# A change to a kernel

A Trainium2 kernel in raw Bass. Each change is traced through the code before it is run; then its result is given, and at the end why.

## The inputs

From the reference program:

~~~python
D_MODEL = 1024
BATCH = 1
SEQ = 512
DEPTH = 2
GRID_W = 64
CTX_LEN = 256
NORM_EPS = 1e-6
HEAD_DIM = D_MODEL // 16
GLA_HEADS = 4
GLA_DV = HEAD_DIM
GLA_DK = HEAD_DIM // 2
GLA_GATE_RANK = 16
GLA_TAU = 16.0
GLA_CHUNK = 64
NAT_HEADS = 4
NAT_DH = HEAD_DIM
NAT_WIN_R = 8
NAT_WIN_C = 16
DIFF_HEADS = 4
DIFF_DH = HEAD_DIM
Q_BLOCK = 128
ROPE_BASE = 10000.0
PEER_HEADS = 8
PEER_NKEYS = 128
PEER_EXPERTS = PEER_NKEYS * PEER_NKEYS
PEER_QDIM = 128
PEER_HALF = PEER_QDIM // 2
PEER_TOPK = 16
PEER_TOKEN_BLOCK = 128
GLA_WIDTH = GLA_HEADS * GLA_DV
NAT_WIDTH = NAT_HEADS * NAT_DH
DIFF_WIDTH = DIFF_HEADS * 2 * DIFF_DH
MIX_WIDTH = GLA_WIDTH + NAT_WIDTH + DIFF_WIDTH
PROJ_SIZES = (GLA_HEADS * GLA_DK, GLA_HEADS * GLA_DK, GLA_WIDTH, GLA_WIDTH, GLA_GATE_RANK, GLA_GATE_RANK,
              NAT_WIDTH, NAT_WIDTH, NAT_WIDTH, DIFF_WIDTH, DIFF_WIDTH, DIFF_WIDTH)
PROJ_WIDTH = sum(PROJ_SIZES)
kernel_name = "hybrid_gla_natten_diffattn_peer_dit"
def setup_inputs(seed: int = 0) -> dict:
    key = jax.random.key(seed)
    ks = jax.random.split(key, 21)
    D = D_MODEL
    def nrm(k, shape, s):
        return jax.random.normal(k, shape, jnp.float32) * s
    return {
        "x": nrm(ks[0], (BATCH, SEQ, D), 1.0),
        "c": nrm(ks[1], (BATCH, D), 1.0),
        "ctx": nrm(ks[2], (BATCH, CTX_LEN, D), 1.0),
        "c_ctx": nrm(ks[3], (D,), 1.0),
        "ada_w": nrm(ks[4], (DEPTH, D, 6 * D), 0.5 * D ** -0.5),
        "ada_b": nrm(ks[5], (DEPTH, 6 * D), 0.01),
        "norm1_g": 1.0 + nrm(ks[6], (DEPTH, D), 0.02),
        "norm2_g": 1.0 + nrm(ks[7], (DEPTH, D), 0.02),
        "w_in": nrm(ks[8], (DEPTH, D, PROJ_WIDTH), D ** -0.5),
        "gla_gate_up": nrm(ks[9], (DEPTH, 2, GLA_GATE_RANK, GLA_HEADS * GLA_DK), GLA_GATE_RANK ** -0.5),
        "gla_gate_b": 1.0 + nrm(ks[10], (DEPTH, 2, GLA_HEADS * GLA_DK), 0.1),
        "gla_norm_g": 1.0 + nrm(ks[11], (DEPTH, GLA_WIDTH), 0.02),
        "nat_rpb": nrm(ks[12], (DEPTH, NAT_HEADS, 2 * NAT_WIN_R - 1, 2 * NAT_WIN_C - 1), 0.1),
        "diff_lambda": nrm(ks[13], (DEPTH, 4, DIFF_DH), 0.1),
        "diff_norm_g": 1.0 + nrm(ks[14], (DEPTH, DIFF_WIDTH), 0.02),
        "w_out": nrm(ks[15], (DEPTH, MIX_WIDTH, D), MIX_WIDTH ** -0.5),
        "peer_wq": nrm(ks[16], (DEPTH, D, PEER_HEADS * PEER_QDIM), D ** -0.5),
        "peer_subkeys": nrm(ks[17], (DEPTH, 2, PEER_NKEYS, PEER_HALF), PEER_HALF ** -0.5),
        "peer_u": nrm(ks[18], (DEPTH, PEER_EXPERTS, D), D ** -0.5),
        "peer_v": nrm(ks[19], (DEPTH, PEER_EXPERTS, D), PEER_HEADS ** -0.5),
        "final_g": 1.0 + nrm(ks[20], (D,), 0.02),
    }
def setup_inputs(seed=0):
    import zlib
    import numpy as np
    out = dict(_drawn_inputs(seed))
    spreads = {}
    factors = {'ada_b': 3.184,
     'norm1_g': 5.821,
     'norm2_g': 15.387,
     'gla_gate_b': 5.074,
     'gla_norm_g': 8.0,
     'nat_rpb': 8.0,
     'diff_lambda': 5.866,
     'diff_norm_g': 37.867,
     'final_g': 8.747}
    for name, (base, spread) in spreads.items():
        noise = np.random.default_rng([zlib.crc32(name.encode()), seed]).standard_normal(out[name].shape)
        drawn = base * np.exp(spread * noise) if base else spread * noise
        out[name] = jnp.asarray(drawn.astype(out[name].dtype))
    for name, factor in factors.items():
        out[name] = (out[name] * factor).astype(out[name].dtype)
    return out
~~~

## The kernel

This version passes the check below. Parts that the changes do not touch are left out, as marked.

~~~python
from contextlib import ExitStack
from math import exp as _exp
import numpy as np
import concourse.bass as bass
from concourse import mybir
ALU = mybir.AluOpType
ACT = mybir.ActivationFunctionType
F32 = mybir.dt.float32
U8 = mybir.dt.uint8
U32 = mybir.dt.uint32
AX_X = mybir.AxisListType.X
P = 128
D = 1024
KD = D // P
# ... lines 15 to 31 left out
PH, TOPK, NKEYS = 8, 16, 128
SLOTS = PH * TOPK
EXPERTS = NKEYS * NKEYS
RING = 8
NEG = -3.0e38
# ... lines 37 to 42 left out
    for a, pos in enumerate((t // GRID_W, t % GRID_W)):
# ... lines 44 to 58 left out
    iota = np.broadcast_to(np.arange(16, dtype=np.float32), (P, 16))
# ... lines 60 to 63 left out
class Stage:
    def __init__(self, nc, name):
        self.nc, self.name, self.sems, self.gathers, self.stack = nc, name, [], [], ExitStack()
    def sem(self, name):
        s = self.stack.enter_context(self.nc.semaphore(f"{self.name}_{name}"))
        self.sems.append(s)
        return s
    def sb(self, name, shape, dt=F32):
        return self.stack.enter_context(self.nc.sbuf_tensor(f"{self.name}_{name}", shape, dt))
    def ps(self, name, shape):
        return self.stack.enter_context(self.nc.psum_tensor(f"{self.name}_{name}", shape, F32))
    def __enter__(self):
        return self
    def __exit__(self, *e):
        if e[0] is None:
            with self.nc.Block() as block:
                @block.sync
                def _(sp):
                    for s in self.sems:
                        sp.sem_clear(s)
                if self.gathers:
                    @block.gpsimd
                    def _(pool):
                        pool.dma_reset()
# ... lines 88 to 100 stand in the diff
    return bass.AP(ap.tensor, ap.offset, [[0, n]] + [list(x) for x in ap.ap][-1:])
class Model:
    pass
def setup(nc, m):
    NC, RINGW = 12, 4
    with Stage(nc, "setup") as st:
        w = st.sb("ada", [P, RINGW, KD, 512])
        cond = st.sb("cond", [2 * KD, P])
        silu_rows = st.sb("silurows", [2 * KD, P])
        rows = st.sb("rows", [2, NC * 512])
        pad = st.sb("pad", [DEPTH * HEADS * 15, P])
        acc = st.ps("acc", [P, 4, 512])
        tr = st.ps("tr", [P, 512])
        consts, conds, biases, rpb = st.sem("consts"), st.sem("conds"), st.sem("biases"), st.sem("rpb")
        ada = [st.sem(f"ada{i}") for i in range(RINGW)]
        silu_ready, used, added = st.sem("silu"), st.sem("used"), st.sem("added")
# ... lines 117 to 173 left out
def norm_modulate(nc, m, l, gain, which, t0, HT, st, block, ht, rows_of, H=None, after=None, squares=True):
# ... lines 175 to 178 left out
    tr = st.ps("htr", [P, 2, 2, 512])
    rows, ssq, mean, root, inv = (st.sem(x) for x in ("mod_rows", "ssq", "mean", "root", "inv"))
    coef, hs, hb, trs, shifts = (st.sem(x) for x in ("coef", "hscaled", "h", "htr", "shifts"))
    ev0, ev1 = ht
    tiles = list(range(t0, NT))
# ... lines 184 to 259 left out
        acc = st.ps("acc", [P, BANKS, 512])
# ... lines 261 to 314 left out
        def sb(name, shape, dt=F32):
            return ctx.enter_context(nc.sbuf_tensor(name, shape, dt))
        m.X = sb("X", [P, NT, D])
        m.silu = sb("silu", [P, 2, KD])
# ... lines 319 to 321 left out
        m.ident = m.small[:, 0:P]
        m.block = m.small[:, P:P + 256]
        m.window = m.small[:, P + 256:P + 256 + GRID_W]
        m.iota = m.small[:, P + 256 + GRID_W:SMALL]
        m.ug = [ctx.enter_context(nc.semaphore(f"u_rows{i}")) for i in range(RING)]
        m.vg = [ctx.enter_context(nc.semaphore(f"v_rows{i}")) for i in range(RING)]
# ... lines 328 to 354 left out
def bcast(ap, at, n):
    dims = [list(x) for x in ap.ap]
    return bass.AP(ap.tensor, ap.offset, dims[:at] + [[0, n]] + dims[at:])
def stretch(ap, n):
    dims = [list(x) for x in ap.ap]
    assert dims[-1][1] == 1
    return bass.AP(ap.tensor, ap.offset, dims[:-1] + [[0, n]])
# ... lines 362 to 364 left out
    orders = [[0, 1, 2, 3, 4, 5], [1, 0, 5, 4, 3, 2]]
    with ExitStack() as ctx:
        def sb(name, shape):
            return ctx.enter_context(nc.sbuf_tensor(f"gla{l}_{name}", shape, F32))
        QT, KT = sb("QT", [P, TOK]), sb("KT", [P, TOK])
        B = sb("B", [P, 2, NT, P + 1])
        QW = sb("QW", [P, 2, TOK])
        S = sb("S", [P, 2, NT, 256])
        gla_gates(nc, m, l, PR, QT, KT, B, QW, S, orders)
        gla_scores(nc, m, l, t0, PR, Y, QT, KT, B, QW, S, orders)
def gla_gates(nc, m, l, PR, QT, KT, B, QW, S, orders):
    with Stage(nc, f"gates{l}") as st:
# ... lines 377 to 381 left out
        U = st.sb("U", [P, 2, 256])
        tr = st.ps("tr", [P, 2, 512])
        Z = st.ps("Z", [P, 2, 1024])
        acc = st.ps("acc", [P, 2, 512])
        small, btr, bready, trs, qk, evq, evk, evg, zs = (st.sem(x) for x in (
            "small", "btr", "bready", "trs", "qk", "evq", "evk", "evg", "zs"))
        lns, expd, expw, gs, minz, kw, ktr, kn, us, upd, chain, aux, args = (st.sem(x) for x in (
            "lns", "expd", "expw", "gs", "minz", "kw", "ktr", "kn", "us", "upd", "chain", "aux", "args"))
        zbs = st.sem("zbs")
        steps = [(d, n) for n in range(NT - 1) for d in range(2)]
        with nc.Block() as block:
# ... lines 393 to 433 left out
            def _(act):
# ... lines 435 to 451 left out
                    nc.scalar.activation(e3, first, ACT.Exp, scale=1.0 / TAU).then_inc(expw, 1)
                    nc.scalar.activation(g3, second, ACT.Exp, scale=1.0 / TAU).then_inc(expw, 1)
                    nc.scalar.activation(tot[:, d], B[:, d, :, P], ACT.Exp, scale=1.0 / TAU).then_inc(expd, 1)
                for i, (d, n) in enumerate(steps):
                    act.wait_ge(ktr, i + 1)
# ... lines 457 to 463 stand in the diff
                dve.wait_ge(btr, 1)
                nc.vector.tensor_copy(bcol[:], acc[:, 0, 0:2]).then_inc(bready, 1)
                for t in range(NT):
                    dve.wait_ge(trs, t + 1)
                    nc.vector.tensor_scalar(QT[:, t * P:(t + 1) * P], tr[:, t % 2, 0:P], 32 ** -0.5, None, ALU.mult).then_inc(evq, 1)
                    nc.vector.tensor_copy(GT[:, :, t * P:(t + 1) * P], tr[0:16, t % 2, 2 * P:4 * P].rearrange(
                        "p (d n) -> p d n", d=2)).then_inc(evg, 1)
                dve.wait_ge(bready, 1)
                for d in range(2):
                    dve.wait_ge(zs, d + 1)
                    nc.vector.tensor_scalar(g[:, d], Z[:, d, 0:TOK], bcol[:, d:d + 1], None, ALU.add).then_inc(zbs, 1)
                for d in range(2):
# ... lines 476 to 478 left out
                    for t in range(NT):
                        ins = nc.vector.tensor_tensor_scan(B[:, d, t, 1:P + 1], ones[:], g[:, d, t * P:(t + 1) * P], 0.0,
# ... lines 481 to 500 left out
def gla_scores(nc, m, l, t0, PR, Y, QT, KT, B, QW, S, orders):
    tiles = [(d, t) for d in range(2) for t in range(t0, NT)]
    n_dir = NT - t0
    BANKS = 6
    POOL_HEADS = 2
    with Stage(nc, f"glascore{l}") as st:
        levels = st.sb("levels", [P, NLEV, P])
        masks = st.sb("masks", [P, 2, NLEV, P], U8)
        K = st.sb("K", [P, 3, NLEV - 1, P])
        Q = st.sb("Q", [P, 2, NLEV, HEADS, P])
        A = st.sb("A", [P, 2, HEADS, P])
        sc = st.ps("sc", [P, BANKS, 512])
        O = st.ps("O", [P, 2, 512])
# ... lines 514 to 656 left out
def attention(nc, m, l, PR, Y, kind):
    diff = kind == "diff"
    maps = 2 if diff else 1
    last = l == DEPTH - 1
    CQ = 4 if diff else 2
# ... lines 662 to 670 left out
    with Stage(nc, f"{kind}{l}") as st:
        QT, KT = st.sb("QT", [P, CQ, 2, TOK]), st.sb("KT", [P, CQ, TOK])
        E = st.sb("E", [P, 2, maps, TOK])
        AT = st.sb("AT", [P, 2, TOK])
        stat = st.sb("stat", [P, 3, 16])
        S = st.ps("S", [P, 2, 1024])
        tr = st.ps("tr", [P, 2, 512])
        O = st.ps("O", [P, 2, 512])
        names = ("prep", "evq", "evk", "scores", "negs", "exps", "sums", "chain", "probs", "trs", "eva", "evb", "outs",
                 "oev")
        prep, evq, evk, scores, negs, exps, sums, chain, probs, trs, eva, evb, outs, oev = (st.sem(x) for x in names)
# ... lines 682 to 688 left out
        else:
# ... lines 690 to 697 left out
            g_gains, g_silus, g_chain, g_mean, g_root = (st.sem(x) for x in ("ggains", "gsilus", "gchain", "gmean", "groot"))
            rotary, biases, biased, pchain = st.sem("rotary"), st.sem("biases"), st.sem("biased"), st.sem("pchain")
        with nc.Block() as block:
            @block.sync
            def _(sp):
# ... lines 703 to 709 left out
                for half in range(2):
                    for h in range(HEADS):
                        src = bass.AP(row.tensor, (l * HEADS + h) * 15 * GRID_W * P + GRID_W - 1, [[P - 1, GRID_W], [GRID_W * P, 15], [1, GRID_W]])
                        sp.dma_start(bias[GRID_W * half:GRID_W * half + GRID_W, h, half:half + 15], src).then_inc(biases, 16)
            @block.gpsimd
# ... lines 715 to 721 stand in the diff
                    nc.gpsimd.tensor_tensor(b[:, h], b[:, h], bcast(m.window, 1, 14), ALU.add).then_inc(biased, 1)
                pool.wait_ge(rotary, 16)
                for t in range(CT, NT):
                    cos = bcast(rope[:, t - CT, 0:64], 1, 8)
                    sin = rope[:, t - CT, 64:128].rearrange("p (a h f) -> p a h f", a=2, h=2)
                    for c0 in (DQ, DK):
# ... lines 728 to 730 left out
                        for half in range(2):
                            src = x.rearrange("p (g a h f) -> p g a h f", g=8, a=2, h=2)[:, :, :, 1 - half]
                            dst = r2[:].rearrange("p (g a h f) -> p g a h f", g=8, a=2, h=2)[:, :, :, half]
                            ins = nc.gpsimd.tensor_tensor(dst, src, bcast(sin[:, :, half], 1, 8), ALU.mult)
# ... lines 735 to 737 left out
            def _(pe):
                for t in range(NT):
# ... lines 740 to 742 left out
                    for c in range(CQ):
                        mm = nc.tensor.transpose(S[:, t % 2, 512 + c * P:512 + (c + 1) * P], PR[:, t, k0 + c * P:k0 + (c + 1) * P], m.ident)
                    for c in range(CQ if t >= tq else 0):
                        mm = nc.tensor.transpose(S[:, t % 2, c * P:(c + 1) * P], PR[:, t, q0 + c * P:q0 + (c + 1) * P], m.ident)
# ... lines 747 to 789 left out
            def _(act):
# ... lines 791 to 831 left out
                for u in range(N):
# ... lines 833 to 838 left out
                    nc.scalar.activation(AT[:, u % 2, 0:n], tr[:, 0, 0:n], ACT.Copy).then_inc(eva, 1)
                    if diff and u >= 2:
                        final(u - 2)
                    if not diff and u == SILU_AT:
                        nc.scalar.activation(g_silu[:, tq:NT], PR[:, tq:NT, GR:GR + 256], ACT.Silu).then_inc(g_silus, 1)
                    if not diff and u == ROOT_AT:
                        act.wait_ge(g_mean, 1)
                        nc.scalar.activation(g_stat[:, 2, 0:n_out * HEADS], g_stat[:, 1, 0:n_out * HEADS], ACT.Sqrt).then_inc(g_root, 1)
                if diff:
                    final(N - 2)
# ... lines 849 to 855 stand in the diff
                    dve.wait_ge(prep, t + 1)
                    nc.vector.tensor_copy(KT[:, :, t * P:(t + 1) * P], S[:, t % 2, 512:512 + CQ * P].rearrange(
                        "p (c n) -> p c n", n=P)).then_inc(evk, 1)
                if diff:
                    dve.wait_ge(loads, 16)
                    nc.vector.tensor_tensor_reduce(out=sq[:, 0:64], in0=lam[:, 0], in1=lam[:, 1], scale=1.0, scalar=0.0,
                                                   op0=ALU.mult, op1=ALU.add, accum_out=lamv[:, 0:1])
                    nc.vector.tensor_tensor_reduce(out=sq[:, 64:128], in0=lam[:, 2], in1=lam[:, 3], scale=1.0, scalar=0.0,
                                                   op0=ALU.mult, op1=ALU.add, accum_out=lamv[:, 1:2]).then_inc(lams, 1)
# ... lines 865 to 884 left out
                def combine(u):
# ... lines 886 to 889 left out
                    if diff:
# ... lines 891 to 893 left out
                        nc.vector.scalar_tensor_tensor(out=E[:, s, 0, 0:nk], in0=E[:, s, 1, 0:nk], scalar=stat[:, r, 10:11],
                                                       in1=E[:, s, 0, 0:nk], op0=ALU.mult, op1=ALU.add).then_inc(probs, 1)
                    elif wide[u]:
                        link(nc.vector.tensor_tensor(stat[:, r, 6:7], stat[:, r, 4:5], stat[:, r, 5:6], ALU.add))
                        link(nc.vector.reciprocal(stat[:, r, 8:9], stat[:, r, 6:7]))
                    else:
                        link(nc.vector.reciprocal(stat[:, r, 8:9], stat[:, r, 4:5]))
                def final(u):
                    t, h = units[u]
# ... lines 903 to 909 stand in the diff
                        done(nc.vector.tensor_tensor(g_sq[:, tq:NT], o, o, ALU.mult))
                    elif step == 1:
                        done(nc.vector.tensor_reduce(g_stat[:, 0, 0:n], g_sq[:, tq:NT].rearrange("p t (h v) -> p (t h) v", v=64),
                                                     AX_X, ALU.add))
                    elif step == 2:
                        nc.vector.tensor_scalar(g_stat[:, 1, 0:n], g_stat[:, 0, 0:n], 1.0 / 64, EPS, ALU.mult, ALU.add).then_inc(g_mean, 1)
# ... lines 916 to 949 left out
def out_project(nc, m, l, t0, Y):
    tiles = list(range(t0, NT))
    n = len(tiles) * HEADS
    rstat = m.rstat
    with Stage(nc, f"out{l}") as st:
        w = st.sb("w", [P, KD, D])
        gate = st.sb("gate", [P, 2, D])
        YT = st.sb("YT", [P, KD, TOK])
        part = st.sb("part", [P, 2, 512])
        tr = st.ps("tr", [P, 2, 2, 512])
        acc = st.ps("acc", [P, 4, 512])
        gain, junk = st.sb("gain", [P, 512]), st.sb("junk", [P, D])
        squared = st.sem("squared")
        gains, means, roots, chain, normed = (st.sem(x) for x in ("gains", "means", "roots", "chain", "normed"))
        ws, gates, trs, ev0, ev1, prods, scaled, added = (st.sem(x) for x in (
            "w", "gates", "trs", "ev0", "ev1", "prods", "scaled", "added"))
        with nc.Block() as block:
# ... lines 967 to 973 left out
            def _(pe):
                for i, t in enumerate(tiles):
# ... lines 976 to 978 left out
                    for k in range(KD):
                        if k == KD // 2:
                            pe.wait_ge(normed, i + 1)
                        mm = nc.tensor.transpose(tr[:, i % 2, k // 4, (k % 4) * P:(k % 4 + 1) * P],
# ... lines 983 to 985 left out
                for i, t in enumerate(tiles):
                    pe.wait_ge(ev0, i + 1)
                    pe.wait_ge(ev1, i + 1)
                    for half in range(2):
# ... lines 990 to 992 left out
                        for k in range(KD):
                            mm = nc.tensor.matmul(acc[:, j % 4], YT[:, k, t * P:(t + 1) * P], w[:, k, half * 512:(half + 1) * 512],
# ... lines 995 to 997 left out
            def _(act):
                act.wait_ge(means, 1)
                nc.scalar.activation(rstat[:, 2, 0:n], rstat[:, 1, 0:n], ACT.Sqrt).then_inc(roots, 1)
                for i, t in enumerate(tiles):
                    act.wait_ge(trs, i + 1)
                    nc.scalar.activation(YT[:, 0:4, t * P:(t + 1) * P], tr[:, i % 2, 0].rearrange("p (k n) -> p k n", n=P),
                                         ACT.Copy).then_inc(ev0, 1)
                for i, t in enumerate(tiles):
                    act.wait_ge(added, 2 * i + 2)
                    if i:
                        act.wait_ge(squared, i)
# ... lines 1009 to 1015 stand in the diff
                dve.wait_ge(roots, 1)
                link(nc.vector.reciprocal(rstat[:, 3, 0:n], rstat[:, 2, 0:n]))
                def evacuate(i):
                    t = tiles[i]
                    dve.wait_ge(trs, i + 1)
                    nc.vector.tensor_copy(YT[:, 4:8, t * P:(t + 1) * P],
                                          tr[:, i % 2, 1].rearrange("p (k n) -> p k n", n=P)).then_inc(ev1, 1)
                for i, t in enumerate(tiles):
                    for h in range(HEADS):
                        o = Y[:, t, 512 + h * 128:640 + h * 128]
                        ins = nc.vector.scalar_tensor_tensor(out=o, in0=o, scalar=rstat[:, 3, i * HEADS + h:i * HEADS + h + 1],
# ... lines 1027 to 1048 left out
def finish(nc, m, out):
    with Stage(nc, "finish") as st:
        g, junk, stat, y = st.sb("g", [P, D]), st.sb("junk", [P, D]), st.sb("stat", [P, 4, LT]), st.sb("y", [P, LT, D])
        rows, ssq, mean, root, inv, ys, stored = (st.sem(x) for x in ("rows", "ssq", "mean", "root", "inv", "y", "stored"))
        with nc.Block() as block:
# ... lines 1054 to 1069 left out
            def _(dve):
# ... lines 1071 to 1076 left out
                for t in range(LT):
                    nc.vector.scalar_tensor_tensor(out=y[:, t], in0=m.X[:, CT + t], scalar=stat[:, 3, t:t + 1], in1=g[:],
                                                   op0=ALU.mult, op1=ALU.mult).then_inc(ys, 1)
def peer(nc, m, l, t0):
    with ExitStack() as ctx:
        def sb(name, shape, dt=F32):
            return ctx.enter_context(nc.sbuf_tensor(f"peer{l}_{name}", shape, dt))
        H = sb("H", [P, NT, D])
        QT = sb("QT", [P, PH, TOK])
        sub = sb("sub", [P, NKEYS])
        s = Model()
        s.QT, s.sub, s.H = QT, sub, H
        s.val, s.idx = sb("val", [P, 2, PH, TOPK]), sb("idx", [P, 2, PH, TOPK], U32)
# ... lines 1090 to 1096 stand in the diff
        with nc.sbuf_tensor(f"H2T{l}", [P, KD, TOK], F32) as HT:
            peer_queries(nc, m, l, t0, HT, s)
        s.turned = sb("turned", [P, 2, P], U32)
        s.dots, s.gelu, s.w = sb("dots", [P, 2, SLOTS]), sb("gelu", [P, SLOTS]), sb("w", [P, SLOTS])
        s.U, s.V = sb("U", [P, RING, D]), sb("V", [P, RING, D])
        s.spread = sb("spread", [P, P * 32])
        s.G, s.part_out = sb("G", [P, 2, D]), sb("partout", [P, D])
        if l + 1 < DEPTH:
            s.ada, s.rows = sb("ada", [P, KD, 256]), sb("adarows", [2, 512])
        peer_tiles(nc, m, l, t0, s)
def peer_queries(nc, m, l, t0, HT, s):
    spans = [(t0 * P, t0 * P + 256), (t0 * P + 256, TOK)]
    work = [(h, a, b) for a, b in spans for h in range(PH)]
    SEARCH_AT = [3, 7, 10, 12] if t0 == 0 else [3, 7, 11, 15]
    SOFT_AFTER = 13 if t0 == 0 else 15
    with Stage(nc, f"query{l}") as st:
        w = st.sb("w", [P, KD, D])
        rows = st.sb("rows", [NKEYS, 2, 64])
        scratch = st.sb("scratch", [P, 6, D])
        acc = st.ps("acc", [P, 2, 512])
        ps = st.ps("keys", [P, 2, 512])
        sems = search_sems(st)
        ws = [st.sem("w0"), st.sem("w1")]
        ht = st.sem("ht0"), st.sem("ht1")
        keys, trs, turned, prods = (st.sem(x) for x in ("keys", "trs", "turned", "prods"))
        with nc.Block() as block:
# ... lines 1123 to 1130 left out
            def _(pe):
                pe.wait_ge(keys, 16)
                nc.tensor.transpose(ps[:, 0, 0:NKEYS], rows[:].rearrange("n s d -> n (s d)"), m.ident).then_inc(trs, 1)
                for i, (h, a, b) in enumerate(work):
                    if i in SEARCH_AT:
                        step = SEARCH_AT.index(i)
# ... lines 1137 to 1143 left out
                    if i >= 2:
                        pe.wait_ge(sems.queries, i - 1)
                    for k in range(KD):
                        mm = nc.tensor.matmul(acc[:, i % 2, 0:b - a], w[:, k, h * P:(h + 1) * P], HT[:, k, a:b],
                                              start=k == 0, stop=k == KD - 1)
                    mm.then_inc(prods, 1)
            @block.scalar
            def _(act):
                for i, (h, a, b) in enumerate(work):
                    act.wait_ge(prods, i + 1)
                    nc.scalar.activation(s.QT[:, h, a:b], acc[:, i % 2, 0:b - a], ACT.Copy).then_inc(sems.queries, 1)
                    if i == SOFT_AFTER:
# ... lines 1156 to 1235 stand in the diff
    T = len(tiles)
    GROUPS, GROUP = 32, 4
    RGROUPS = RING // GROUP
    u_rows, v_rows = (m.a[n].rearrange("l e d -> (l e) d") for n in ("peer_u", "peer_v"))
    more = l + 1 < DEPTH
# ... lines 1241 to 1248 stand in the diff
        ps = st.ps("keys", [P, 2, 512])
        tr = st.ps("tr", [P, 512])
        mod = st.ps("mod", [P, 512])
        sems = search_sems(st)
        ug, vg = m.ug, m.vg
        st.gathers = ug + vg
        dots, gelus, weights, sums, scaled, zeroed, gates = (st.sem(x) for x in (
            "dots", "gelus", "weights", "vsums", "scaled", "zeroed", "gates"))
        etr, wtr, turned, spread = (st.sem(x) for x in ("etr", "wtr", "turned", "spread"))
# ... lines 1258 to 1289 stand in the diff
                    sp.dma_start(s.G[:, stream], row_bcast(mod_row(m, l, stream, 5))).then_inc(gates, 16)
                if more:
                    w, b = m.ada_w[l + 1].rearrange("(k p) n -> p k n", p=P), m.ada_b[l + 1:l + 2]
                    for i in range(CHUNKS):
                        if i:
                            sp.wait_ge(modded, i)
                        sp.dma_start(s.ada[:], w[:, :, i * CW:(i + 1) * CW]).then_inc(adas, 16)
                        if i % 2 == 0:
                            if i:
                                sp.wait_ge(stored, 16 * (i // 2))
                            for row in range(2):
                                sp.dma_start(s.rows[row:row + 1], b[:, i * CW:(i + 2) * CW]).then_inc(rows_in, 16)
# ... lines 1302 to 1307 left out
            def _(act):
                act.wait_ge(zeroed, 1)
                for j in range(T + 1):
                    if j:
                        act.wait_ge(dots, SLOTS * j)
                        if j > 1:
                            act.wait_ge(weights, j - 1)
                        nc.scalar.activation(s.gelu[:], s.dots[:, (j - 1) % 2], ACT.Gelu_apprx_tanh).then_inc(gelus, 1)
                        act.wait_ge(wtr, j)
                        act.wait_ge(sums, GROUPS * (j - 1))
                        for g in range(GROUP):
                            place = bass.AP(s.spread[:].tensor, g * 32 * 32, [[P * 32, P], [33, 32]])
                            ins = nc.scalar.activation(place, tr[:, P + 32 * g:P + 32 * g + 32], ACT.Copy)
                        ins.then_inc(spread, 1)
                    if j + 1 < T:
# ... lines 1323 to 1368 stand in the diff
                        dve.wait_ge(gates, 16 * len(streams))
# ... lines 1370 to 1383 stand in the diff
                        nc.vector.tensor_tensor_reduce(out=s.U[:, n % RING], in0=s.U[:, n % RING], in1=s.H[:, tiles[j]],
                                                       scale=1.0, scalar=0.0, op0=ALU.mult, op1=ALU.add,
# ... lines 1386 to 1408 stand in the diff
    from concourse import mybir as _mybir
    from concourse.bass_utils import run_bass_kernel_spmd as _run
    nc = _bacc.Bacc("TRN2", target_bir_lowering=False, num_devices=1)
    arrays, args = {}, {}
    for name, a in list(inputs.items()) + list(shape_constants().items()):
        a = _np.ascontiguousarray(a)
        arrays[f"in_{name}_dram"] = a
        args[name] = nc.dram_tensor(f"in_{name}_dram", a.shape, _mybir.dt.from_np(a.dtype), kind="ExternalInput").ap()
# ... lines 1417 to 1420 left out
~~~

## The check

Each version is built for the chip and then run in the instruction-level simulator with its race detector on. The run must end, and the outputs must be finite and agree with the reference within bounds. A version can fail by a data race, a semaphore race, a deadlock, NaN or inf, wrong values, a read of memory that it has not written, or a refusal by the build. The simulator fills memory that was never written with NaN and refuses most reads of bytes that still belong to an earlier tile. The race detector takes semaphore waits and drains, with what follows from them, as order. Queue order serves between TensorE's matmuls and transposes, except in the row-tile case below; on another engine it does not order a compute instruction's write after an earlier compute instruction's read, whatever the distance. It also counts as data races, when nothing orders them, two engines on one PSUM bank and 32-partition quadrant, reads included; two matmuls from different row tiles of one tiling mode into one bank and quadrant; and two Pool instructions in which different Q7 cores both read or both write the same 16 partitions, the cores being counted from each operand's start partition. A wait on an engine's compute instruction covers its earlier compute instructions. Most reads of SBUF or PSUM bytes last written under another tensor's name are refused, padding included.

## Change 1, to the kernel above

~~~diff
--- before.py
+++ after.py
@@ -88,13 +88,17 @@
                         for s in self.gathers:
                             pool.sem_clear(s)
         self.stack.close()
-def linker(eng, sem):
-    count = [0]
-    def link(ins):
-        count[0] += 1
-        ins.then_inc(sem, 1)
-        eng.wait_ge(sem, count[0])
-    return link
+class Chain:
+    def __init__(self, eng, sem):
+        self.eng, self.sem, self.count = eng, sem, 0
+    def mark(self, ins):
+        self.count += 1
+        ins.then_inc(self.sem, 1)
+        return self.count
+    def hold(self, at):
+        self.eng.wait_ge(self.sem, at)
+    def __call__(self, ins):
+        self.hold(self.mark(ins))
 def load(eng, dst, src, sem):
     eng.dma_start(dst, src).then_inc(sem, 16)
 def row_bcast(ap, n=P):
@@ -457,7 +461,7 @@
                     nc.scalar.activation(KN[:, d, orders[d][n]], tr[:, i % 2, 0:P], ACT.Copy).then_inc(kn, 1)
             @block.vector
             def _(dve):
-                link = linker(dve, chain)
+                link = Chain(dve, chain)
                 nc.vector.memset(ones[:], 1.0)
                 nc.vector.memset(B[:, :, :, 0:1], 0.0)
                 link(nc.vector.memset(S[:, :, 0], 0.0))
@@ -715,7 +719,7 @@
             def _(pool):
                 if diff:
                     return
-                link = linker(pool, pchain)
+                link = Chain(pool, pchain)
                 pool.wait_ge(biases, 128)
                 b = bias[:, :, 1:15]
                 for h in range(HEADS):
@@ -849,7 +853,7 @@
                     final(N - 1)
             @block.vector
             def _(dve):
-                link = linker(dve, chain)
+                link = Chain(dve, chain)
                 nc.vector.memset(QT[64:128, :, 0], 0.0).then_inc(zeroed, 1)
                 nc.vector.memset(QT[0:64, :, 1], 0.0).then_inc(zeroed, 1)
                 for t in range(NT):
@@ -903,7 +907,7 @@
                     dve.wait_ge(outs, u + 1)
                     nc.vector.tensor_scalar(Y[:, t, y0 + h * dv:y0 + (h + 1) * dv], O[:, u % 2, 0:dv], stat[:, u % 3, 8:9],
                                             None, ALU.mult).then_inc(oev, 1)
-                done = None if diff else linker(dve, g_chain)
+                done = None if diff else Chain(dve, g_chain)
                 def gla_output(step):
                     o, n = Y[:, tq:NT, 0:256], n_out * HEADS
                     if step == 0:
@@ -1009,7 +1013,7 @@
                     nc.scalar.activation(junk[:], m.X[:, t], ACT.Square, accum_out=m.ssq[:, t:t + 1]).then_inc(squared, 1)
             @block.vector
             def _(dve):
-                link = linker(dve, chain)
+                link = Chain(dve, chain)
                 nc.vector.tensor_scalar(rstat[:, 1, 0:n], rstat[:, 0, 0:n], 1.0 / 128, EPS, ALU.mult, ALU.add).then_inc(means, 1)
                 dve.wait_ge(gains, 16)
                 link(nc.vector.tensor_scalar(gain[:], gain[:], 1.0 - lam_init(l), None, ALU.mult))
@@ -1090,7 +1094,7 @@
         s.top, s.pos = sb("top", [P, PH, TOPK]), sb("pos", [P, PH, TOPK], U32)
         s.rest, s.cand = sb("rest", [P, 2, NKEYS]), sb("cand", [P, 256])
         s.idxf, s.part, s.partf = sb("idxf", [P, 2, PH, TOPK]), sb("part", [P, 2, SLOTS], U32), sb("partf", [P, 2, SLOTS])
-        s.hot, s.sel = sb("hot", [P, SLOTS, TOPK]), sb("sel", [P, 3, SLOTS])
+        s.hot, s.sel = sb("hot", [P, SLOTS // 2, TOPK]), sb("sel", [P, 3, SLOTS])
         s.soft, s.sums = sb("soft", [P, SLOTS]), sb("sums", [P, 2, PH])
         s.chosen, s.expert, s.gate = sb("chosen", [P, 2, SLOTS]), sb("expert", [P, 2, SLOTS], U32), sb("gate", [P, 2, SLOTS])
         s.iota = m.iota
@@ -1156,80 +1160,119 @@
                         softmax_exp(nc, act, s, sems, 0)
             @block.vector
             def _(dve):
-                link = linker(dve, sems.chain)
+                link = Chain(dve, sems.chain)
                 dve.wait_ge(trs, 1)
                 nc.vector.tensor_copy(s.sub[:], ps[:, 0, 0:NKEYS]).then_inc(turned, 1)
-                for h in range(PH):
-                    search(nc, dve, link, s, sems, ps, h)
-                select(nc, dve, link, s, sems, l, 0, 0)
+                for _ in retrieve(nc, dve, link, s, sems, ps, l, 0, 0):
+                    pass
 def key_scores(nc, pe, s, sems, ps, step, queries):
-    if step:
-        pe.wait_ge(sems.searched, 2 * step)
+    if step >= 2:
+        pe.wait_ge(sems.searched, 2 * (step - 1))
     for n in range(2 * step, 2 * step + 2):
         h = n % PH
         for half in range(2):
             rows = slice(64 * half, 64 * half + 64)
-            mm = nc.tensor.matmul(ps[:, half, n % 2 * NKEYS:(n % 2 + 1) * NKEYS], queries[rows, h],
+            mm = nc.tensor.matmul(ps[:, half, n % 4 * NKEYS:(n % 4 + 1) * NKEYS], queries[rows, h],
                                   s.sub[rows], start=True, stop=True)
     mm.then_inc(sems.keyed, 1)
 def search(nc, dve, link, s, sems, ps, n):
     h = n % PH
     dve.wait_ge(sems.keyed, n // 2 + 1)
-    cols = slice(n % 2 * NKEYS, (n % 2 + 1) * NKEYS)
+    cols = slice(n % 4 * NKEYS, (n % 4 + 1) * NKEYS)
     val, idx = s.val[:, :, h], s.idx[:, :, h]
     for half in range(2):
         ins = nc.vector.max(val[:, half, 0:8], ps[:, half, cols])
-    link(ins)
+    at = link.mark(ins)
+    yield
+    link.hold(at)
     for half in range(2):
         nc.vector.max_index(idx[:, half, 0:8], val[:, half, 0:8], ps[:, half, cols])
         ins = nc.vector.match_replace(s.rest[:, half], val[:, half, 0:8], ps[:, half, cols], NEG)
     ins.then_inc(sems.searched, 1)
+    yield
     dve.wait_ge(sems.searched, n + 1)
     for half in range(2):
         ins = nc.vector.max(val[:, half, 8:16], s.rest[:, half])
-    link(ins)
+    at = link.mark(ins)
+    yield
+    link.hold(at)
     for half in range(2):
         nc.vector.max_index(idx[:, half, 8:16], val[:, half, 8:16], s.rest[:, half])
     cand = s.cand[:].rearrange("p (i j) -> p i j", j=TOPK)
-    link(nc.vector.tensor_tensor(cand, stretch(val[:, 0].rearrange("p (i o) -> p i o", o=1), TOPK), bcast(val[:, 1], 1, TOPK), ALU.add))
+    at = link.mark(nc.vector.tensor_tensor(cand, stretch(val[:, 0].rearrange("p (i o) -> p i o", o=1), TOPK),
+                                           bcast(val[:, 1], 1, TOPK), ALU.add))
+    yield
+    link.hold(at)
     top, pos, rest = s.top[:, h], s.pos[:, h], s.rest[:].rearrange("p a b -> p (a b)")
-    link(nc.vector.max(top[:, 0:8], s.cand[:]))
+    at = link.mark(nc.vector.max(top[:, 0:8], s.cand[:]))
+    yield
+    link.hold(at)
     nc.vector.max_index(pos[:, 0:8], top[:, 0:8], s.cand[:])
-    link(nc.vector.match_replace(rest, top[:, 0:8], s.cand[:], NEG))
-    link(nc.vector.max(top[:, 8:16], rest))
-    link(nc.vector.max_index(pos[:, 8:16], top[:, 8:16], rest))
+    at = link.mark(nc.vector.match_replace(rest, top[:, 0:8], s.cand[:], NEG))
+    yield
+    link.hold(at)
+    at = link.mark(nc.vector.max(top[:, 8:16], rest))
+    yield
+    link.hold(at)
+    at = link.mark(nc.vector.max_index(pos[:, 8:16], top[:, 8:16], rest))
+    yield
+    link.hold(at)
 def select(nc, dve, link, s, sems, l, j, place):
     largest = s.top[:, :, 0:1]
     nc.vector.tensor_tensor(s.soft[:].rearrange("p (h k) -> p h k", k=TOPK), s.top[:], stretch(largest, TOPK),
                             ALU.subtract).then_inc(sems.shifted, 1)
     pos = s.pos[:].rearrange("p h k -> p (h k)")
     nc.vector.tensor_scalar(s.part[:, 0], pos, 4, None, ALU.logical_shift_right)
-    nc.vector.tensor_scalar(s.part[:, 1], pos, 15, None, ALU.bitwise_and)
-    link(nc.vector.tensor_copy(s.idxf[:], s.idx[:]))
-    link(nc.vector.tensor_copy(s.partf[:], s.part[:]))
+    at = link.mark(nc.vector.tensor_scalar(s.part[:, 1], pos, 15, None, ALU.bitwise_and))
+    yield
+    link.hold(at)
+    nc.vector.tensor_copy(s.idxf[:], s.idx[:])
+    at = link.mark(nc.vector.tensor_copy(s.partf[:], s.part[:]))
+    yield
+    HH = PH // 2
     for half in range(2):
-        link(nc.vector.tensor_tensor(s.hot[:], stretch(s.partf[:, half].rearrange("p (n o) -> p n o", o=1), TOPK),
-                                     bcast(s.iota, 1, SLOTS), ALU.is_equal))
-        hot = s.hot[:].rearrange("p (h k) j -> p h k j", h=PH)
-        link(nc.vector.tensor_tensor(hot, hot, bcast(s.idxf[:, half], 2, TOPK), ALU.mult))
-        link(nc.vector.tensor_reduce(s.sel[:, half], s.hot[:], AX_X, ALU.add))
-    link(nc.vector.scalar_tensor_tensor(out=s.sel[:, 2], in0=s.sel[:, 0], scalar=float(NKEYS), in1=s.sel[:, 1],
-                                        op0=ALU.mult, op1=ALU.add))
-    link(nc.vector.tensor_scalar(s.chosen[:, place], s.sel[:, 2], float(l * EXPERTS), None, ALU.add))
+        for a in range(0, PH, HH):
+            heads = slice(a * TOPK, (a + HH) * TOPK)
+            link.hold(at)
+            at = link.mark(nc.vector.tensor_tensor(s.hot[:], stretch(s.partf[:, half, heads].rearrange("p (n o) -> p n o", o=1), TOPK),
+                                                   bcast(s.iota, 1, HH * TOPK), ALU.is_equal))
+            yield
+            link.hold(at)
+            hot = s.hot[:].rearrange("p (h k) j -> p h k j", h=HH)
+            at = link.mark(nc.vector.tensor_tensor(hot, hot, bcast(s.idxf[:, half, a:a + HH], 2, TOPK), ALU.mult))
+            yield
+            link.hold(at)
+            at = link.mark(nc.vector.tensor_reduce(s.sel[:, half, heads], s.hot[:], AX_X, ALU.add))
+            yield
+    link.hold(at)
+    at = link.mark(nc.vector.scalar_tensor_tensor(out=s.sel[:, 2], in0=s.sel[:, 0], scalar=float(NKEYS), in1=s.sel[:, 1],
+                                                  op0=ALU.mult, op1=ALU.add))
+    yield
+    link.hold(at)
+    at = link.mark(nc.vector.tensor_scalar(s.chosen[:, place], s.sel[:, 2], float(l * EXPERTS), None, ALU.add))
     dve.wait_ge(sems.soft, j + 1)
     soft = s.soft[:].rearrange("p (h k) -> p h k", k=TOPK)
-    link(nc.vector.tensor_reduce(s.sums[:, 0], soft, AX_X, ALU.add))
-    link(nc.vector.reciprocal(s.sums[:, 1], s.sums[:, 0]))
-    link(nc.vector.tensor_tensor(s.gate[:, place].rearrange("p (h k) -> p h k", k=TOPK), soft,
-                                 stretch(s.sums[:, 1].rearrange("p (h o) -> p h o", o=1), TOPK), ALU.mult))
+    also = link.mark(nc.vector.tensor_reduce(s.sums[:, 0], soft, AX_X, ALU.add))
+    yield
+    link.hold(at)
     nc.vector.tensor_copy(s.expert[:, place], s.chosen[:, place]).then_inc(sems.chosen, 1)
+    link.hold(also)
+    at = link.mark(nc.vector.reciprocal(s.sums[:, 1], s.sums[:, 0]))
+    yield
+    link.hold(at)
+    nc.vector.tensor_tensor(s.gate[:, place].rearrange("p (h k) -> p h k", k=TOPK), soft,
+                            stretch(s.sums[:, 1].rearrange("p (h o) -> p h o", o=1), TOPK), ALU.mult).then_inc(sems.gated, 1)
+def retrieve(nc, dve, link, s, sems, ps, l, j, place):
+    for h in range(PH):
+        yield from search(nc, dve, link, s, sems, ps, PH * j + h)
+    yield from select(nc, dve, link, s, sems, l, j, place)
 def softmax_exp(nc, act, s, sems, j):
     act.wait_ge(sems.shifted, j + 1)
     nc.scalar.activation(s.soft[:], s.soft[:], ACT.Exp).then_inc(sems.soft, 1)
 def search_sems(st):
     sems = Model()
-    sems.queries, sems.keyed, sems.searched, sems.shifted, sems.soft, sems.chosen, sems.chain = (
-        st.sem(x) for x in ("queries", "keyed", "searched", "shifted", "soft", "chosen", "chain"))
+    sems.queries, sems.keyed, sems.searched, sems.shifted, sems.soft, sems.chosen, sems.gated, sems.chain = (
+        st.sem(x) for x in ("queries", "keyed", "searched", "shifted", "soft", "chosen", "gated", "chain"))
     return sems
 def peer_tiles(nc, m, l, t0, s):
     tiles = list(range(t0, NT))
@@ -1241,8 +1284,13 @@
     CW = 256
     CHUNKS = 6 * D // CW
     MOD_AT, MOD_ADD = [4, 10, 16, 22], [56, 104]
-    STEP_AT, SEARCH_AT, SELECT_AT = [0, 6, 12, 18], [10 + 11 * h for h in range(PH)], 100
-    EXPERTS_AT, WEIGHTS_AT, OUT_AT = 8, 5, 16
+    STEP_AT, SIDE_AT = [0, 2, 6, 10], 8
+    EXPERTS_AT, WEIGHTS_AT, WTR_AT = 9, 2, 1
+    LAG = 16
+    OUT_AT, TURNED_AT = LAG + 12, 48
+    U_ALL, V_ALL = T * SLOTS, T * SLOTS
+    FIRST_V = SLOTS + LAG
+    TAIL = U_ALL - FIRST_V
     streams = [0, 1] if t0 < CT else [0]
     with Stage(nc, f"tile{l}") as st:
         acc = st.ps("acc", [P, 2, 2, 512])
@@ -1258,32 +1306,45 @@
         adas, rows_in, modded, added, stored = (st.sem(x) for x in ("adas", "rowsin", "modded", "added", "stored"))
         def token(k):
             return 32 * (k % GROUP) + k // GROUP
+        def v_slot(v):
+            if v < TAIL:
+                return s.V[:, v % RING], vg[v % RING], 16 * (v // RING + 1)
+            q = v - TAIL
+            if q % (2 * RING) < RING:
+                return s.V[:, q % RING], vg[q % RING], 16 * (TAIL // RING + q // (2 * RING) + 1)
+            return s.U[:, q % RING], ug[q % RING], 16 * (U_ALL // RING + q // (2 * RING) + 1)
         with nc.Block() as block:
             @block.gpsimd
             def _(pool):
-                for j in range(T + 1):
-                    if j == 0:
+                for n in range(FIRST_V + V_ALL):
+                    j, k = n // SLOTS, n % SLOTS
+                    if n == 2 * RING:
                         nc.gpsimd.memset(s.spread[:], 0.0).then_inc(zeroed, 1)
-                    if 0 < j < T:
-                        pool.wait_ge(sems.chosen, j)
-                    if j:
-                        pool.wait_ge(turned, j)
-                    for k in range(SLOTS):
-                        if j < T:
-                            n = j * SLOTS + k
-                            if n >= RING:
-                                pool.wait_ge(dots, n - RING + 1)
-                            pool.indirect_dma_start(s.U[:, n % RING], None, u_rows, bass.IndirectOffsetOnAxis(
-                                ap=s.expert[:, j % 2, k:k + 1], axis=0)).then_inc(ug[n % RING], 16)
-                        if j:
-                            n = (j - 1) * SLOTS + k
-                            if n >= RING and n % GROUP == 0:
-                                pool.wait_ge(sums, n // GROUP - RGROUPS + 1)
-                            e = token(k)
-                            pool.indirect_dma_start(s.V[:, n % RING], None, v_rows, bass.IndirectOffsetOnAxis(
-                                ap=s.turned[:, (j - 1) % 2, e:e + 1], axis=0)).then_inc(vg[n % RING], 16)
-                for done in ug + vg:
-                    pool.wait_ge(done, 16 * (T * SLOTS // RING))
+                    if n < U_ALL:
+                        if j and k == 0:
+                            pool.wait_ge(sems.chosen, j)
+                        if n >= RING:
+                            pool.wait_ge(dots, n - RING + 1)
+                        pool.indirect_dma_start(s.U[:, n % RING], None, u_rows, bass.IndirectOffsetOnAxis(
+                            ap=s.expert[:, j % 2, k:k + 1], axis=0)).then_inc(ug[n % RING], 16)
+                    v = n - FIRST_V
+                    if v >= 0:
+                        i, e = v // SLOTS, token(v % SLOTS)
+                        if v % SLOTS == 0:
+                            pool.wait_ge(turned, i + 1)
+                        if v % GROUP == 0:
+                            if TAIL + RING <= v < TAIL + 2 * RING:
+                                pool.wait_ge(dots, U_ALL - RING + v % RING + GROUP)
+                            elif v >= TAIL + 2 * RING:
+                                pool.wait_ge(sums, v // GROUP - 2 * RGROUPS + 1)
+                            elif v >= RING:
+                                pool.wait_ge(sums, v // GROUP - RGROUPS + 1)
+                        place, done, _ = v_slot(v)
+                        pool.indirect_dma_start(place, None, v_rows, bass.IndirectOffsetOnAxis(
+                            ap=s.turned[:, i % 2, e:e + 1], axis=0)).then_inc(done, 16)
+                for v in range(V_ALL - 2 * RING, V_ALL):
+                    _, done, count = v_slot(v)
+                    pool.wait_ge(done, count)
             @block.sync
             def _(sp):
                 for stream in streams:
@@ -1323,46 +1384,52 @@
                         softmax_exp(nc, act, s, sems, j)
             @block.tensor
             def _(pe):
-                for j in range(T + 1):
-                    if j:
+                for G in range((FIRST_V + V_ALL) // GROUP):
+                    j, g = G // GROUPS, G % GROUPS
+                    if j + 1 < T and g in STEP_AT:
+                        i = STEP_AT.index(g)
+                        queries = s.QT[:, :, tiles[j + 1] * P:(tiles[j + 1] + 1) * P]
+                        key_scores(nc, pe, s, sems, ps, 4 * j + i, queries)
+                    if more and j < CHUNKS // 4 and g in MOD_AT:
+                        i = 4 * j + MOD_AT.index(g)
+                        pe.wait_ge(adas, 16 * (i + 1))
+                        if i >= 2 and i % 2 == 0:
+                            pe.wait_ge(added, i // 2)
+                        for k in range(KD):
+                            mm = nc.tensor.matmul(mod[0:2, i % 2 * CW:i % 2 * CW + CW], m.silu[:, :, k], s.ada[:, k],
+                                                  start=k == 0, stop=k == KD - 1)
+                        mm.then_inc(modded, 1)
+                    if 0 < j <= T and g == WTR_AT:
                         pe.wait_ge(weights, j)
-                        pe.wait_ge(turned, min(j, T))
+                        pe.wait_ge(turned, j)
+                        if j > 1:
+                            pe.wait_ge(spread, j - 1)
                         nc.tensor.transpose(tr[:, P:2 * P], s.w[:], m.ident).then_inc(wtr, 1)
-                        pe.wait_ge(spread, j)
-                    for g in range(GROUPS):
-                        if j + 1 < T and g in STEP_AT:
-                            i = STEP_AT.index(g)
-                            queries = s.QT[:, :, tiles[j + 1] * P:(tiles[j + 1] + 1) * P]
-                            key_scores(nc, pe, s, sems, ps, 4 * j + i, queries)
-                        if more and j < CHUNKS // 4 and g in MOD_AT:
-                            i = 4 * j + MOD_AT.index(g)
-                            pe.wait_ge(adas, 16 * (i + 1))
-                            if i >= 2 and i % 2 == 0:
-                                pe.wait_ge(added, i // 2)
-                            for k in range(KD):
-                                mm = nc.tensor.matmul(mod[0:2, i % 2 * CW:i % 2 * CW + CW], m.silu[:, :, k], s.ada[:, k],
-                                                      start=k == 0, stop=k == KD - 1)
-                            mm.then_inc(modded, 1)
-                        if j < T and g == EXPERTS_AT:
-                            if j:
-                                pe.wait_ge(sems.chosen, j)
-                            nc.tensor.transpose(tr[:, 0:P], s.chosen[:, j % 2], m.ident).then_inc(etr, 1)
+                    if j < T and g == EXPERTS_AT:
                         if j:
-                            if g == 0 and j >= 3:
-                                pe.wait_ge(scaled, j - 2)
-                            for i in range(GROUP):
-                                n = (j - 1) * SLOTS + g * GROUP + i
-                                pe.wait_ge(vg[n % RING], 16 * (n // RING + 1))
-                            for half in range(2):
-                                for i in range(GROUP):
-                                    n, e = (j - 1) * SLOTS + g * GROUP + i, 32 * i + g
-                                    mm = nc.tensor.matmul(acc[32 * i:32 * i + 32, (j - 1) % 2, half], s.spread[:, e * 32:e * 32 + 32],
-                                                          s.V[:, n % RING, 512 * half:512 * half + 512],
-                                                          start=g == 0, stop=g == GROUPS - 1)
-                            mm.then_inc(sums, 1)
+                            pe.wait_ge(sems.chosen, j)
+                            pe.wait_ge(spread, j)
+                        nc.tensor.transpose(tr[:, 0:P], s.chosen[:, j % 2], m.ident).then_inc(etr, 1)
+                    V = G - FIRST_V // GROUP
+                    if V >= 0:
+                        i, g = V // GROUPS, V % GROUPS
+                        if g == 0:
+                            pe.wait_ge(spread, i + 1)
+                            if i >= 2:
+                                pe.wait_ge(scaled, i - 1)
+                        for c in range(GROUP):
+                            _, done, count = v_slot(V * GROUP + c)
+                            pe.wait_ge(done, count)
+                        for half in range(2):
+                            for c in range(GROUP):
+                                e = 32 * c + g
+                                mm = nc.tensor.matmul(acc[32 * c:32 * c + 32, i % 2, half], s.spread[:, e * 32:e * 32 + 32],
+                                                      v_slot(V * GROUP + c)[0][:, 512 * half:512 * half + 512],
+                                                      start=g == 0, stop=g == GROUPS - 1)
+                        mm.then_inc(sums, 1)
             @block.vector
             def _(dve):
-                link = linker(dve, sems.chain)
+                link = Chain(dve, sems.chain)
                 def add_out(j):
                     dve.wait_ge(sums, GROUPS * (j + 1))
                     if j == 0:
@@ -1370,14 +1437,18 @@
                     stream = 1 if tiles[j] < CT else 0
                     nc.vector.tensor_tensor(s.part_out[:], acc[:, j % 2].rearrange("p a b -> p (a b)"), s.G[:, stream],
                                             ALU.mult).then_inc(scaled, 1)
+                    yield
                     dve.wait_ge(scaled, j + 1)
                     link(nc.vector.tensor_tensor(m.X[:, tiles[j]], m.X[:, tiles[j]], s.part_out[:], ALU.add))
                 def weigh(j):
                     dve.wait_ge(gelus, j + 1)
                     if j:
+                        dve.wait_ge(sems.gated, j)
                         dve.wait_ge(wtr, j)
                     nc.vector.tensor_tensor(s.w[:], s.gate[:, j % 2], s.gelu[:], ALU.mult).then_inc(weights, 1)
                 for j in range(T):
+                    finding = retrieve(nc, dve, link, s, sems, ps, l, j, (j + 1) % 2) if j + 1 < T else iter(())
+                    adding = add_out(j - 2) if j >= 2 else iter(())
                     for k in range(SLOTS):
                         n = j * SLOTS + k
                         dve.wait_ge(ug[n % RING], 16 * (n // RING + 1))
@@ -1386,23 +1457,22 @@
                                                        accum_out=s.dots[:, j % 2, k:k + 1]).then_inc(dots, 1)
                         if j and k == WEIGHTS_AT:
                             weigh(j - 1)
-                        if j >= 2 and k == OUT_AT:
-                            add_out(j - 2)
-                        if k == 4 * EXPERTS_AT + 8:
+                        if k in (OUT_AT, OUT_AT + 2):
+                            next(adding, None)
+                        elif k == TURNED_AT:
                             dve.wait_ge(etr, j + 1)
                             nc.vector.tensor_copy(s.turned[:, j % 2], tr[:, 0:P]).then_inc(turned, 1)
-                        if j + 1 < T and k in SEARCH_AT:
-                            search(nc, dve, link, s, sems, ps, PH * j + SEARCH_AT.index(k))
-                        if j + 1 < T and k == SELECT_AT:
-                            select(nc, dve, link, s, sems, l, j, (j + 1) % 2)
+                        elif k >= SIDE_AT:
+                            next(finding, None)
                         if more and k in MOD_ADD:
                             i = 2 * j + MOD_ADD.index(k)
                             dve.wait_ge(modded, 2 * (i + 1))
                             dve.wait_ge(rows_in, 32 * (i + 1))
                             nc.vector.tensor_tensor(s.rows[:], s.rows[:], mod[0:2], ALU.add).then_inc(added, 1)
                 weigh(T - 1)
-                add_out(T - 2)
-                add_out(T - 1)
+                for j in (T - 2, T - 1):
+                    for _ in add_out(j):
+                        pass
 def kernel(**inputs):
     import numpy as _np
     import concourse.bacc as _bacc
~~~

### Trace

1. Hunks, in order.
   - `linker` becomes class `Chain`, with `mark`, `hold` and `__call__`.
   - Five hunks replace `linker(...)` in gates, attention (Pool, Vector, `done`) and out_project.
   - `s.hot` shrinks from SLOTS to SLOTS // 2 rows.
   - peer_queries drives a generator `retrieve`.
   - `key_scores` waits for `searched` at `2 * (step - 1)` and uses columns `n % 4`. `search` reads `n % 4` and yields 8 times.
   - `select` yields 17 times, handles `hot` in halves of heads and increments the new `gated`.
   - peer_tiles has new constants (LAG = 16, FIRST_V = 144, TAIL). `v_slot` lends the U ring to V gathers in the tail, and the Pool loop runs over n.
   - The PE loop runs over G, with V groups 36 behind.
   - On Vector, `add_out` becomes a generator and `finding` advances once per k. `weigh` waits for `gated`.

2. Does `Chain` keep the linker's behaviour? `__call__` is `self.hold(self.mark(ins))`: count up, increment, wait for the same count. That is the old order, so the five replacements are equal.

3. Do the split holds inside `search` still protect its buffers? Segment 1 marks `max`, and `link.hold(at)` precedes `max_index`. `match_replace` writes `s.rest`; its last reader in the previous head is the `max_index` into pos 8:16, which was held. `cand` is marked after the `max_index` into idx 8:16, so the hold on it also covers the read of `rest` before the next `match_replace` writes it. `add_out` may add a mark in between, but it is a later count from the same engine, and `hold(at)` with an older value is still met in order. SBUF is ordered here.

4. Does `hot` at half size work? It is [P, 64, 16]. For a = 0 and 4, `heads` is 0:64 and 64:128, and the iota broadcast count is HH * TOPK = 64. Each `tensor_reduce` is marked and held before the next `is_equal` overwrites `hot`. The shapes agree.

5. Does `finding` finish within a tile? There are 8 * 8 + 17 = 81 yields, so 82 `next` calls. k runs 8..127 without 28, 30 and 48, giving 117 calls. The last needed falls at k = 92. `chosen` is therefore raised before tile j+1. `weigh(j)` waits for `gated` j. The write of `gate[:, place]` at k = 92 follows the read at k = 2 through many chain waits.

6. Ring slots, with T = 6: U_ALL = 768, TAIL = 624, and 624 % 8 = 0. v = 623 uses V[7], count 16 * 78. v = 624 has q = 0: V[0], count 16 * 79, after `sums` 155, which covers v up to 619 and so the slot's last user 616..619. v = 632 has q = 8: U[0], count 16 * 97, after `dots` 768 - 8 + 0 + 4 = 764, which covers U gathers 760..763. v = 640 returns to V[0] with `sums` 157, covering group 156 (v = 624..627). v = 767 has q = 143: U[7], count 16 * 105. The slots are reused in order.

7. Is `turned[:, j % 2]` overwritten while tile j-2's gathers read it? The last of these is v = 128(j-1) - 1. The copy at k = 48 waits `etr` j+1, issued at G = 32j+9. By then PE has waited for V groups up to 32(j-1)+4, all of tile j-2 included. That closes it.

8. The `tr` bank: the w transpose at G = 32j+1 waits `turned` j and `spread` j-1. The expert transpose at g = 9 waits `spread` j. ACT reads after `wtr` j and Vector reads after `etr`. PE never writes this bank beside a reader.

9. Deadlock? ACT's spread j needs `sums` 32(j-1), reached at G = 32j+3, and PE waits for `spread` j at g = 4. PE at g = 1 needs `weights` j, given at k = 2. PE at g = 10 needs `searched` 8j+4, given near k = 35. PE at g = 16 needs `added` 2j+1, at k = 56; Pool's lag would block Vector on this only from about k = 73. Vector at k = 104 needs `modded` 4j+4 from g = 22. No cycle appears. `add_out(j-2)` at k = 28 needs `sums` 32(j-1), done at G = 32j+3, also earlier.

10. The key-score banks. `ps = st.ps("keys", [P, 2, 512])` has one 2 KiB bank per half. The four slots `n % 4 * NKEYS` are 512 bytes each, all in the same bank: heads 0..3 share bank half 0 and again bank half 1. Disjoint columns give no separation by bytes; the Trainium skill's page "PSUM — Partial Sum Buffer" says a different address in the same bank and quadrant still collides, and that guarding goes by bank × quadrant.

11. Is a PE write of step s ordered after Vector's reads of step s-1? The wait was `pe.wait_ge(sems.searched, 2 * step)`; it is now `if step >= 2: pe.wait_ge(sems.searched, 2 * (step - 1))`. Tile 0, j = 0: step 0 at G = 0 writes heads 0 and 1 in columns 0:256 of both banks and raises `keyed` to 1. Step 1 at G = 2 has no `searched` wait and writes columns 256:512 of both banks. Vector's `search` for n = 0 waits `keyed` >= 1 and issues `max(val[:, half, 0:8], ps[:, half, cols])` at k = 8. It does not wait for `keyed` 2. Output covers 128 partitions, so every quadrant is shared.

12. Could another wait order that pair? Between G = 0 and G = 2 in tile 0, PE reaches only `g == WTR_AT` (skipped for j = 0); MOD_AT starts at 4, and V is negative. In the other direction, Vector at k = 8 waits `ug` of n = 8; Pool waited only `dots`. Neither side waits for the other.

13. A middle trip, j = 1: step 5 at G = 34 waits `searched` 8, all of tile 0's heads. Vector reads head 8 at tile 1, k = 8, after `keyed` 5, while step 5 raises `keyed` 6. Pool at n = 136 has no V gather yet, so nothing connects them. Step 6 at G = 38 waits `searched` 10, heads 8 and 9; heads 10 and 11 are read by `max`, `max_index` and `match_replace` from the same banks unordered with its writes.

14. The query stage issues the same function at `SEARCH_AT` positions i = 3, 7, 10, 12. Lines 1137 to 1143 are left out, so an extra wait there is unknown. The printed PE waits are on `sems.queries`, given by ACT, which does not follow the search. The peer_tiles case needs no hidden line.

15. Weighing. The generator splits, the ring lending and the lag all close; no deadlock or bad value was found. The unordered PE write against Vector reads of one bank and all quadrants exists on every schedule as a missing order, whether or not the cycles overlap. It first stands at step 1 against heads 0 and 1, possibly already in the query stage. The forecast is a data race of the PSUM bank kind.

Verdict before the run: it fails with a data race (chance of passing: 6 in 100).

### Result

The version failed with a data race.

~~~text
PsumBankConflict: PSUM bank conflict (core 0): PE WRITE(query0_keys) and the earlier DVE READ(query0_keys) both use PSUM bank 2, partitions 0-31, and nothing orders them: the earlier instruction is DVE instruction #744 and engine PE is only synchronized with DVE instructions through #724.
Prior Instruction I-5442 : DVE MatchReplace out=[dt.float32@peer0_rest_set:[[256, 128], [1, 128]]] in=[dt.float32@peer0_val_set+16:[[256, 128], [1, 8]], dt.float32@query0_keys_set+128:[[1024, 128], [1, 128]]] imm_value=-3e+38 
Current Instruction I-5262 :  PE Matmult wait:S[query0_queries]>=4 out=[dt.float32@query0_keys_set+256:[[1024, 128], [1, 128]]] in=[dt.float32@peer0_sub_set:[[128, 64], [1, 128]], dt.float32@peer0_QT_set+1536:[[6144, 64], [1, 128]]] start_tensor_calc=True stop_tensor_calc=True tile_size=(64, 128) tile_position=(0, 0) 
~~~

## Trying a fix

Steps 10, 11 and 14 found this fault: in the query stage, the Matmult into `query0_keys` from column 256 is a later `key_scores` step; DVE MatchReplace #744 reads column 128 of the same bank 2, and PE is synchronized only through #724.

~~~diff
--- before.py
+++ after.py
@@ -1169,24 +1169,26 @@
     if step >= 2:
         pe.wait_ge(sems.searched, 2 * (step - 1))
-    for n in range(2 * step, 2 * step + 2):
-        h = n % PH
-        for half in range(2):
-            rows = slice(64 * half, 64 * half + 64)
-            mm = nc.tensor.matmul(ps[:, half, n % 4 * NKEYS:(n % 4 + 1) * NKEYS], queries[rows, h],
+    for half in range(2):
+        rows = slice(64 * half, 64 * half + 64)
+        if half:
+            pe.wait_ge(sems.rowed, step + 1)
+        for n in range(2 * step, 2 * step + 2):
+            col = (2 * half + n % 2) * NKEYS
+            mm = nc.tensor.matmul(ps[:, step % 2, col:col + NKEYS], queries[rows, n % PH],
                                   s.sub[rows], start=True, stop=True)
-    mm.then_inc(sems.keyed, 1)
+        mm.then_inc(sems.keyed if half else sems.rowed, 1)
 def search(nc, dve, link, s, sems, ps, n):
     h = n % PH
     dve.wait_ge(sems.keyed, n // 2 + 1)
-    cols = slice(n % 4 * NKEYS, (n % 4 + 1) * NKEYS)
+    scores = [ps[:, n // 2 % 2, (2 * half + n % 2) * NKEYS:(2 * half + n % 2 + 1) * NKEYS] for half in range(2)]
     val, idx = s.val[:, :, h], s.idx[:, :, h]
     for half in range(2):
-        ins = nc.vector.max(val[:, half, 0:8], ps[:, half, cols])
+        ins = nc.vector.max(val[:, half, 0:8], scores[half])
     at = link.mark(ins)
     yield
     link.hold(at)
     for half in range(2):
-        nc.vector.max_index(idx[:, half, 0:8], val[:, half, 0:8], ps[:, half, cols])
-        ins = nc.vector.match_replace(s.rest[:, half], val[:, half, 0:8], ps[:, half, cols], NEG)
+        nc.vector.max_index(idx[:, half, 0:8], val[:, half, 0:8], scores[half])
+        ins = nc.vector.match_replace(s.rest[:, half], val[:, half, 0:8], scores[half], NEG)
     ins.then_inc(sems.searched, 1)
     yield
@@ -1272,6 +1274,6 @@
 def search_sems(st):
     sems = Model()
-    sems.queries, sems.keyed, sems.searched, sems.shifted, sems.soft, sems.chosen, sems.gated, sems.chain = (
-        st.sem(x) for x in ("queries", "keyed", "searched", "shifted", "soft", "chosen", "gated", "chain"))
+    sems.queries, sems.keyed, sems.rowed, sems.searched, sems.shifted, sems.soft, sems.chosen, sems.gated, sems.chain = (
+        st.sem(x) for x in ("queries", "keyed", "rowed", "searched", "shifted", "soft", "chosen", "gated", "chain"))
     return sems
 def peer_tiles(nc, m, l, t0, s):
~~~

Each step fills one bank, chosen by parity, with four blocks of 128 columns. The kept wait for `2 * (step - 1)` then covers every earlier reader of that bank, in both stages. The two row tiles now share a bank, so `rowed` orders them; `keyed` follows both. No PSUM is added, only one semaphore per stage. The risk is a fault hidden later in the tile stage, or the detector's view of the PE self-wait. Chance of passing: 77 in 100.

The patched version passed the check.

The pass confirms the cause: with alternate banks, the one-step-ahead wait is enough in the simulator; it was not run on a chip. The patch cures the fault and keeps the lookahead. It gives up the overlap of a step's two row tiles, and `rowed` was not tested alone. "covers every earlier reader" is too wide: step 0 of the query stage has no `searched` wait, though `tensor_copy(s.sub[:]` read that bank earlier; a left-out line likely orders it.

## Why change 1 failed

The deciding rule is on the Trainium skill's page "PSUM — Partial Sum Buffer": guard by bank × quadrant, not by address. Before the change two steps shared these banks too, but `if step: pe.wait_ge(sems.searched, 2 * step)` put each step's writes after all score reads of the step before.

On a chip, that page gives `PSUM_COLLISION` and wrong reads where a TensorE write and a VectorE read overlap. Whether they overlap in time here was not run.

The trace in hindsight. Steps 10 and 11 decided it. The recounts of step 5 (82 calls, last at k = 92), step 6 (counts 79, 97, 105), step 7 and step 9 (k = 73) hold.

Step 14 is false in "The printed PE waits are on `sems.queries`": `pe.wait_ge(keys, 16)` is printed as well. That wait does not order the search either, so the finding stands.

Step 13 is false for head 11. Its score reads, at k = 34 and 35 of tile 1, follow the wait for `ug` of n = 162. Pool issues that gather after waiting for `sums` 3 at v = 16, and PE raises that count at G = 38, behind step 6's writes. Head 10, read at k = 24 and 25, stays unordered with them.

Step 14 left the query stage open because lines are left out; the message settles that the race is met there, before the tile stage of steps 11 to 13. The failing run did not reach those tile-stage pairs; in the patched version the alternating banks and the kept wait cover them too.

To carry over. When a change splits a PSUM tensor into more column slots and relaxes the reuse wait by one step, check whether the slots share a 2 KiB bank and quadrant: a TensorE write must be ordered against another engine's accesses to that bank and quadrant, not just to its own columns. If the slots are moved to other banks instead, check that no two row tiles then share a bank and quadrant unordered.
